# A change to a kernel

A Trainium2 kernel in raw Bass. Each change is traced through the code before it is run; then its result is given, and at the end why.

## The inputs

From the reference program:

~~~python
D_MODEL = 1024
BATCH = 1
SEQ = 256
DEPTH = 2
N_HEADS_A = 8
HEAD_DIM_A = 64
KV_LATENT = 256
IDX_HEADS = 8
IDX_DIM = 64
TOPK_MAX = 256
Q_BLOCK = 128
SSM_D_INNER = 1024
SSM_HEADS = 16
SSM_HEAD_DIM = SSM_D_INNER // SSM_HEADS
SSM_GROUPS = 2
SSM_STATE = 128
SSM_CONV = 4
SSM_CHUNK = 128
SC_WIDTH = D_MODEL
SC_CONV = 3
D_FF = -(-8 * D_MODEL // (3 * 256)) * 256
EPS = 1e-6
A_SIZES = (N_HEADS_A * HEAD_DIM_A, KV_LATENT, IDX_HEADS * IDX_DIM, IDX_DIM, IDX_HEADS)
B_SIZES = (SSM_D_INNER, SSM_D_INNER + 2 * SSM_GROUPS * SSM_STATE, SSM_HEADS)
D_IN_EVEN = sum(A_SIZES) + sum(B_SIZES)
D_OUT_EVEN = N_HEADS_A * HEAD_DIM_A + SSM_D_INNER
DEPTH_2 = 1
HEAD_DIM = 64
FOX_HEADS = 8
SWA_HEADS = 8
SWA_KV_HEADS = 2
SWA_GROUP = SWA_HEADS // SWA_KV_HEADS
WINDOW = 128
ROPE_THETA = 10000.0
N_GROUPS = 8
EXPERTS_PER_GROUP = 8
N_EXPERTS = N_GROUPS * EXPERTS_PER_GROUP
TOP_K = 2
D_EXPERT = D_MODEL // 2
MOE_BLOCK = 128
FOX_W = FOX_HEADS * HEAD_DIM
N_IN = sum(IN_SPLITS)
def setup_inputs(seed=0):
    out = dict(first_inputs(seed))
    for name, value in second_inputs(seed + 1).items():
        if name != "x":
            out[name + "_2"] = value
    return out
def setup_inputs(seed=0):
    import zlib
    import numpy as np
    out = dict(_drawn_inputs(seed))
    spreads = {}
    factors = {'l0_kv_norm': 5.283,
     'l1_ffn_norm': 3.944,
     'b_gate_2': 8.0,
     'attn_sinks_2': 5.156,
     'b_group_2': 8.0,
     'b_expert_2': 7.894,
     'l0_conv_b': 2.671,
     'l0_ssm_norm': 3.369}
    for name, (base, spread) in spreads.items():
        noise = np.random.default_rng([zlib.crc32(name.encode()), seed]).standard_normal(out[name].shape)
        drawn = base * np.exp(spread * noise) if base else spread * noise
        out[name] = __import__('jax').numpy.asarray(drawn.astype(out[name].dtype))
    for name, factor in factors.items():
        out[name] = (out[name] * factor).astype(out[name].dtype)
    return out
~~~

## The kernel

This version passes the check below. Parts that the changes do not touch are left out, as marked.

~~~python
from contextlib import ExitStack
import numpy as np
import concourse.bass as bass
from concourse import mybir
F32 = mybir.dt.float32
F32R = mybir.dt.float32r
I32 = mybir.dt.int32
ALU = mybir.AluOpType
ACT = mybir.ActivationFunctionType
AX_X = mybir.AxisListType.X
P = 128
T = 256
NT = T // P
D = 1024
KD = D // P
EPS = 1e-6
# ... lines 17 to 29 left out
N_GROUPS = 8
PER_GROUP = 8
N_EXPERTS = 64
D_EXPERT = 512
NE = D_EXPERT // P
CAP = 64
SLOTS = 6
SLOT = 4096
HI_SLOTS = 4
# ... lines 39 to 66 left out
        self.sem = {"act": act_drained, "dve": dve_drained}
# ... lines 68 to 73 left out
        bank = self.cursor % 8
# ... lines 75 to 88 left out
        for name, before in pairs:
# ... lines 90 to 115 left out
        before = self.place[name][1]
        if before is None or before not in self.info:
            return None
        return self.drained(before)
class WeightRing:
# ... lines 121 to 124 left out
        self.last = [None] * SLOTS
        self.unit = {}
    def add(self, name, n_dma, release, slot=None):
        if slot is None:
            slot, self.next = self.next % SLOTS, self.next + 1
        before = self.last[slot]
        self.dmas[slot] += n_dma
        self.unit[name] = (slot, before, 16 * self.dmas[slot])
        self.last[slot] = release
# ... lines 134 to 136 left out
    def landed(self, name):
        slot, _, value = self.unit[name]
# ... lines 139 to 145 left out
    def add(self, name, words, release, at=None):
# ... lines 147 to 158 left out
        last = {}
# ... lines 160 to 165 left out
        self.eng, self.sem, self.base = eng, sem, 0
# ... lines 167 to 170 left out
def program(nc, d, out):
    with ExitStack() as ctx:
        def sb(name, shape, dt=F32):
            return ctx.enter_context(nc.sbuf_tensor(name, shape, dt))
        def sem(name):
            return ctx.enter_context(nc.semaphore(name))
# ... lines 177 to 180 left out
        norm_row = sb("norm_row", [P, D])
        stat = sb("stat", [P, STAT])
        w_router = sb("w_router", [P, KD, 72])
        with ExitStack() as float32_names:
            ring, xn, xnT, arena = [float32_names.enter_context(nc.sbuf_tensor(name, shape, F32)) for name, shape in (
                ("ring", [P, SLOTS, SLOT]), ("xn", [P, NT, D]), ("xnT", [P, KD, T]), ("arena", [P, ARENA]))]
        ring_r = [sb(f"ring_r{i}", [P, SLOT], F32R) for i in range(SLOTS)]
# ... lines 188 to 203 left out
        def few(*shape):
            v = part(stat, stat_at[0], shape)
            stat_at[0] += int(np.prod(shape))
            return v
        def c(name, a=None, b=None):
            at, width = AT[name]
            a, b = (0, width) if a is None else (a, a + 1 if b is None else b)
            return small[:, at + a:at + b]
        ident, tri, strict, ones = c("ident"), c("tri"), c("strict"), c("ones")
# ... lines 213 to 216 left out
        ss, mean, rstd = few(8, NT), few(8, NT), few(8, NT)
# ... lines 218 to 245 left out
        sp = few(7, NT * 16)
# ... lines 247 to 279 left out
        y_lo = carve(D, of=arena_r)
        last_hi, first_w_hi, second_w_hi = (carve(SLOT, of=arena_r) for _ in range(HI_SLOTS - 1))
        sel_g = carve(NT, P)
        sel_gT = carve(T, of=arena_r)
        h_raw = carve(2, 2, D_EXPERT)
        act_e, mid_e = carve(NE, CAP), carve(NE, CAP)
        hT = carve(3, NE, P, of=arena_r)
        w_hi = [first_w_hi, second_w_hi, carve(SLOT, of=arena_r), last_hi]
        fold_g = part(w_router[:, :, :].rearrange("p a b -> p (a b)"), 0, (PER_GROUP, CAP))
        xg, y_hi = part(stream_r, KD * T, (KD, P)), part(stream_r, KD * T + KD * P, (D,))
        stat_at[0] = 48
        r_log = few(NT, 72)
        g_max, g_exp, g_sum, g_w = few(NT), few(NT, 8), few(NT), few(NT)
        g_eq, g_first, g_hot_9 = few(NT, 8), few(NT), few(NT, 9)
        g_hot = g_hot_9[:, :, 0:8]
        e_all, e_sel = few(NT, 64), few(NT, 8)
        e_m1, e_eq1, e_f1, e_hot1 = few(NT), few(NT, 8), few(NT), few(NT, 8)
        e_rest, e_m2, e_eq2, e_f2, e_hot2 = few(NT, 8), few(NT), few(NT, 8), few(NT), few(NT, 8)
# ... lines 298 to 303 stand in the diff
        f_high, f_low, gain4_ready, ffn_scaled = sem("f_high"), sem("f_low"), sem("gain4_ready"), sem("ffn_scaled")
        root12_ready, fox_gates = sem("root12_ready"), sem("fox_gates")
        landed = [sem(f"landed{i}") for i in range(SLOTS)]
        tile_ready, act_drained, dve_drained = sem("tile_ready"), sem("act_drained"), sem("dve_drained")
        dve_step, pool_step = sem("dve_step"), sem("pool_step")
        squares, rstd_ready, xn_ready = sem("squares"), sem("rstd_ready"), sem("xn_ready")
# ... lines 310 to 331 left out
        x_final, scaled_ready = sem("x_final"), sem("scaled_ready")
        y_gated = sem("y_gated")
        r_sub, r_exp, r_gate, r_pass = sem("r_sub"), sem("r_exp"), sem("r_gate"), sem("r_pass")
        e_masked = sem("e_masked")
        x_rows, m_sel, m_xg, m_xg_hi, m_xg_lo = sem("x_rows"), sem("m_sel"), sem("m_xg"), sem("m_xg_hi"), sem("m_xg_lo")
        m_gate_mm, m_sel_turned, m_selT, m_gate = sem("m_gate_mm"), sem("m_sel_turned"), sem("m_selT"), sem("m_gate")
        m_hi, m_lo, m_unit, m_silu, m_h = sem("m_hi"), sem("m_lo"), sem("m_unit"), sem("m_silu"), sem("m_h")
# ... lines 339 to 344 stand in the diff
        def plan_norm(n):
            for j in range(4):
                O.add(f"norm{n}_{j}", "dve" if n in SPLIT_NORMS or j % 2 else "act")
        def plan_attention(kinds, others):
# ... lines 349 to 452 left out
        W = WeightRing(landed)
        S = SplitOrder(W, w_high, w_low)
        for n, last, width, at in (("misc", "ik", N_MISC, HIGH_IN), ("iq", "iq1", 512, None), ("q", "q1", 512, None),
                                   ("xb0", "xb1", 512, HIGH_IN), ("kv", "v1", 0, None), ("xb1", "xb3", 512, None),
                                   ("xb2", "xb5", 512, HIGH_IN), ("z0", "z10", 512, None),
                                   ("z1", "z11", 512, None)):
# ... lines 459 to 487 left out
        for i, (n, last, width) in enumerate((("fq", "fq1", 512), ("fk", "fk1", 512), ("fv", "fv1", 512),
                                              ("misc2", "misc2_1", 264), ("sq", "sq1", 512), ("gf0", "gf1", 512),
                                              ("gf1", "gf3", 512), ("gs0", "gs1", 512), ("gs1", "gs3", 512))):
# ... lines 491 to 496 left out
        MOE = []
        for e in range(PER_GROUP):
            MOE += [("w1", e), ("w3", e)] + ([("w2", e - 2)] if 2 <= e < PER_GROUP - 2 else [])
        MOE += [("w2", e) for e in range(PER_GROUP - 4, PER_GROUP)]
        FOLD_AT = {MOE.index(("w3", e)) + 1: e for e in range(PER_GROUP)}
        TURN_AT = {MOE.index(("w3", e)) + 2: e for e in range(PER_GROUP)}
        SEND_AT, SELT_AT, SELECT_AT, GATHER_AT, GATHERED_AT = 1, 3, 8, 19, 22
        assert len(MOE) == 3 * PER_GROUP and len(MOE) % SLOTS == 0
        MOE_SLOT = [(W.next + u) % SLOTS for u in range(len(MOE))]
        MOE_BEFORE = [W.last[s] for s in MOE_SLOT[:SLOTS]]
# ... lines 507 to 512 stand in the diff
            return bank(name)[:, 0:2 * w].rearrange("p (a b) -> p a b", a=2)
        block = ctx.enter_context(nc.Block())
        def high_half(name):
            _, at, slot, _, words, _ = S.unit[name]
            if at is None:
                return ring_r[slot][:, 0:words]
# ... lines 519 to 523 left out
        NORMS = {0: 0, 1: 1, 2: 2, 3: 3, "first": 4, 4: 5, 5: 6, "last": 7}
# ... lines 525 to 529 left out
        H1_BANK, H3_BANK, Y_BANK, T_BANK, SMALL_BANK, XG_BANK, S_BANK = 0, 1, (4, 5), 6, 7, 3, (2, 3, 7, 4)
# ... lines 531 to 534 left out
        def _(sp):
            sp.dma_start(small[:, 0:N_FIRST], d["small"][:, 0:N_FIRST]).then_inc(small_in, 16)
            sp.dma_start(x[:, :, :], d["x"].rearrange("(a p) n -> p a n", p=P)).then_inc(x_in, 16)
            def load(name, *pieces):
                if W.vacated(name):
                    sp.wait_ge(*W.vacated(name))
                for dst, src in pieces:
                    sp.dma_start(dst, src).then_inc(landed[W.slot(name)], 16)
# ... lines 543 to 576 left out
            sp.dma_start(norm_row[:, :], d["final_norm"].to_broadcast([P, D])).then_inc(row_in, 16)
# ... lines 578 to 590 left out
            sp.wait_ge(x_final, NT)
            sp.dma_start(norm_row[:, :], d["moe_norm"].to_broadcast([P, D])).then_inc(row_in, 16)
            def expert_load(kind, e, u):
                slot = MOE_SLOT[u]
                sp.dma_start(ring[:, slot, :], d[kind][bass.ds(e, 1)].rearrange("a p n -> p (a n)")).then_inc(landed[slot], 16)
            for u, (kind, e) in enumerate(PREFETCH):
                if MOE_BEFORE[u]:
                    sp.wait_ge(*MOE_BEFORE[u])
                expert_load(kind, e, u)
            sp.wait_ge(x_rows, NT)
            sp.dma_start(norm_row[:, :], d["final_norm2"].to_broadcast([P, D])).then_inc(row_in, 16)
            sp.wait_ge(r_pass, 1)
            passes = sp.value_load(passes_i[0:1, 0:1], min_val=1, max_val=T // CAP)
            def rest_of_group(n, g8):
                for u in range(SLOTS, NM):
                    kind, e = MOE[u]
                    sp.wait_ge(m_unit, n * NM + (u - SLOTS + 1))
                    expert_load(kind, g8 + e, u)
            def first_of_group(n, g8):
# ... lines 610 to 628 stand in the diff
            seen = [0]
            def begin(name):
                if O.bank_free(name):
                    pe.wait_ge(*O.bank_free(name))
            def end(name, ins):
# ... lines 634 to 673 left out
            def project_pair(dst, n_norm, u, columns_of):
                for k in range(KD):
                    pe.wait_ge(f_low, n_norm * KD + k + 1)
                    for m in range(2):
                        for i, (a, w) in enumerate(hi_lo_passes(xnT_r, XN_LO[n_norm], *u)):
                            at = columns_of(k, m)
                            last = mm(dst[:, m * T:(m + 1) * T], w[:, at:at + P], a[:, k, :],
                                      start=(k == 0 and i == 0 and m == 0), stop=(k == KD - 1 and i == 2),
                                      skip_group_check=True)
# ... lines 683 to 708 left out
            def out_rows(name, src_hi, src_lo, n, ready=()):
                for tc, h in RES:
                    begin(f"{name}_{tc}{h}")
                for kc in range(4 * n):
                    u_hi, u_lo = halves(f"{name}w{kc // 4}")
# ... lines 714 to 787 left out
            def ffn(n, before):
# ... lines 789 to 795 left out
                def gate_up_row(b, slot, m, k):
                    u_hi, u_lo = unit(b, slot)
                    at = (m * KD + k) * P
                    mm(gu[b % 2][m], u_hi[:, at:at + P], both_halves[:, :, k, :], start=(k == 0), stop=(k == KD - 1),
                       skip_group_check=True)
                    return mm(gu[b % 2][m][:, 1, :], u_lo[:, at:at + P], xnT_r[:, k, :], start=False, stop=(k == KD - 1),
                              skip_group_check=True)
# ... lines 803 to 981 left out
            def out0_part(kc, lo, tokens_of=range(NT)):
                u_hi, u_lo = halves(f"out0w{kc // 4}")
# ... lines 984 to 1109 left out
            def branch_half(n, j, m):
                name, first = f"{n}{j}", 0 if n == "pf" else 4
                u_hi, u_lo = halves(n)
# ... lines 1113 to 1139 left out
            def out2_part(tiles, chunks):
                for tc, h in tiles:
                    for kc in chunks:
                        u_hi, u_lo = halves(f"out2w{kc // 4}")
# ... lines 1144 to 1185 left out
            occupy(6)
            pe.wait_ge(r_gate, 1)
            begin("rank")
            mm(bank("rank")[:, 0:8], strict, g_hot[:, 0, :], start=True, stop=True)
            mm(bank("rank")[:, 8:16], ones, g_hot[:, 0, :], start=True, stop=False)
# ... lines 1191 to 1204 stand in the diff
                last.then_inc(m_unit, 1)
            def fold(e, n):
                pe.wait_ge(m_raw, n * (2 * PER_GROUP) + (2 * e + 2))
                if e == 0:
                    pe.wait_ge(m_gate, n + 1)
                else:
                    pe.wait_ge(m_h, n * PER_GROUP + e)
                for i in range(2):
                    turn = c("fold") if i == 0 else fold_g[:, e, :]
                    for j in range(NE):
# ... lines 1215 to 1233 stand in the diff
                for k in range(KD):
                    for tc in range(NT):
                        last = mm(psum[:, XG_BANK, k * CAP:(k + 1) * CAP], xn[:, tc, k * P:(k + 1) * P], sel_g[:, tc, 0:CAP],
                                  start=(tc == 0), stop=(tc == NT - 1))
                last.then_inc(m_xg, 1)
            def gates_of(n):
                for tc in range(NT):
                    last = mm(psum[:, SMALL_BANK, 0:PER_GROUP], sel_g[:, tc, :], gate8[:, tc, :],
                              start=(tc == 0), stop=(tc == NT - 1))
                last.then_inc(m_gate_mm, 1)
            def turn_selection(n):
                pe.wait_ge(m_gate, n + 1)
                pe.wait_ge(m_scd, n * 4 + 2)
                for tc in range(NT):
                    last = nc.tensor.transpose(psum[:, SMALL_BANK, tc * P:(tc + 1) * P], sel_g[:, tc, :], ident)
                last.then_inc(m_sel_turned, 1)
            def send_back(n):
                for i, (tc, h) in enumerate(RES):
                    pe.wait_ge(m_y_lo, 2 * n + h)
                    for part_y in (y_hi, y_lo):
                        last = mm(psum[:, S_BANK[i], :], sel_gT[:, tc * P:(tc + 1) * P],
# ... lines 1255 to 1260 stand in the diff
            pe.wait_ge(r_pass, 1)
# ... lines 1262 to 1268 stand in the diff
                        if kind == "w2":
                            expert_out(u, n)
                        else:
                            expert_in(u, n)
                        if u == 0:
                            with pe.If(g < 1):
                                pe.wait_ge(r_gate, 2)
                                gates_of(n)
                        if u in FOLD_AT:
                            fold(FOLD_AT[u], n)
                        if u == SEND_AT:
                            with pe.If(g > 0):
                                send_back(n)
# ... lines 1282 to 1296 stand in the diff
            def square(n, source, dump=(xn[:, 0, :], xn[:, 1, :])):
                for tc in range(NT):
                    act.wait_ge(*source(tc))
                    A(dump[tc], x[:, tc, :], ACT.Square, accum_out=ss[:, NORMS[n], tc:tc + 1]).then_inc(squares, 1)
            def added(name):
                return lambda tc: O.drained(f"{name}_{tc}1")
            def norm_T(n):
                for j in (0, 2):
                    act.wait_ge(*O.ready(f"norm{n}_{j}"))
# ... lines 1306 to 1309 left out
            def norm_T_hi(n):
                for j in range(4):
                    act.wait_ge(*O.ready(f"norm{n}_{j}"))
# ... lines 1313 to 1316 left out
            def split(name):
                act.wait_ge(*W.landed(name))
# ... lines 1319 to 1321 left out
                A(hi, ring[:, W.slot(name), 0:hi.shape[-1]], ACT.Copy).then_inc(w_high, 1)
# ... lines 1323 to 1445 left out
            def square_group(i):
                cc, g = i // 2, i % 2
                act.wait_ge(y_gated, i + 1)
                A(xs[:, cc, g * 512:(g + 1) * 512], y_tok[:, cc, g * 512:(g + 1) * 512], ACT.Square,
                  accum_out=ssg[:, cc, g:g + 1]).then_inc(y_sq, 1)
            def group_hi(g):
                for j in (2 * g, 2 * g + 1):
                    act.wait_ge(*O.ready(f"yT{j}"))
                    for kk in range(2):
                        k = 2 * j + kk
                        last = A(mix_hi[:, 4 + k, :], bank(f"yT{j}")[:, kk * T:(kk + 1) * T], ACT.Copy,
                                 scale=c("ssm_norm", k))
# ... lines 1458 to 1540 left out
            def square_row(n, tc):
                act.wait_ge(*O.drained(f"out2_{tc}1"))
                A(xn[:, tc, :], x[:, tc, :], ACT.Square, accum_out=ss[:, NORMS[n], tc:tc + 1]).then_inc(squares, 1)
            square_row(5, 0)
            for tc, h in RES[:3]:
                name = f"norm5_{tc}{h}"
                act.wait_ge(*O.ready(name))
                A(xnT[:, 4 * h:4 * h + 4, tc * P:(tc + 1) * P], bank(name).rearrange("p (k t) -> p k t", k=4),
                  ACT.Copy).then_inc(act_drained, 1)
# ... lines 1550 to 1556 left out
            passes = act.value_load(passes_i[0:1, 0:1], min_val=1, max_val=T // CAP)
            def split_hi(u, n):
                at = u % NM
                act.wait_ge(landed[MOE_SLOT[at]], n * (16 * PER_SLOT) + (MOE_BASE[at] + 16 * (u // SLOTS + 1)))
                act.wait_ge(m_unit, n * NM + (u - HI_SLOTS + 1))
                A(w_hi[u % HI_SLOTS], ring[:, MOE_SLOT[at], :], ACT.Copy).then_inc(m_hi, 1)
            def gathered(n):
                act.wait_ge(m_xg, n + 1)
                A(xg[:, :, 0:CAP], psum[:, XG_BANK, :].rearrange("p (k c) -> p k c", k=KD), ACT.Copy).then_inc(m_xg_hi, 1)
# ... lines 1566 to 1606 stand in the diff
            step = Steps(dve, dve_step)
            def drain(name, ins):
                ins.then_inc(dve_drained, 1)
                dve.wait_ge(*O.drained(name))
            def norm(n):
                for j in (1, 3):
                    dve.wait_ge(*O.ready(f"norm{n}_{j}"))
                    for kk in range(2):
                        k = 2 * j + kk
                        last = V.tensor_scalar(xnT[:, k, :], bank(f"norm{n}_{j}")[:, kk * T:(kk + 1) * T], c(GAIN[n], k),
                                               None, ALU.mult)
                    last.then_inc(dve_drained, 1)
            def split(name):
# ... lines 1620 to 1622 left out
                V.tensor_tensor(ring_r[slot][:, 0:words], ring[:, slot, 0:words], hi, ALU.subtract).then_inc(w_low, 1)
            def norm_rows(n):
                for tc in range(NT):
                    dve.wait_ge(rstd_ready, tc + 1)
                    V.tensor_scalar(xn[:, tc, :], x[:, tc, :], rstd[:, NORMS[n], tc:tc + 1], None,
                                    ALU.mult).then_inc(xn_ready, 1)
            def norm_lo(n, pairs=range(4)):
                if n in (0, 4):
                    dve.wait_ge(*O.ready(f"norm{n}_3"))
                for j in pairs:
                    dve.wait_ge(x_high, 4 * n + j + 1)
                    for kk in range(2):
                        k = 2 * j + kk
                        V.scalar_tensor_tensor(XN_LO[n][:, k, :], bank(f"norm{n}_{j}")[:, kk * T:(kk + 1) * T], gain(n, k),
                                               xnT_r[:, k, :].bitcast(F32), ALU.mult, ALU.subtract).then_inc(f_low, 1)
# ... lines 1638 to 1641 left out
            def scaled_norm(n, done, row):
                dve.wait_ge(row_in, row)
                for tc in range(NT):
                    dve.wait_ge(rstd_ready, NT * NORMS[n] + tc + 1)
                    V.scalar_tensor_tensor(x[:, tc, :], x[:, tc, :], rstd[:, NORMS[n], tc:tc + 1], norm_row[:, :],
                                           ALU.mult, ALU.mult).then_inc(done, 1)
                    dve.wait_ge(done, tc + 1)
# ... lines 1649 to 1734 left out
            def ffn(n, after):
# ... lines 1736 to 1738 left out
                def hidden(i, b, rows_read=None):
                    j, b = i * FFN_RING + (n * NF + b + 1), b % 2
                    gate, up = gu[b]
                    dve.wait_ge(ffn_in, j)
                    V.tensor_reduce(gate_n[:, b, :], gate.rearrange("p i t -> p t i"), AX_X, ALU.add).then_inc(gate_summed, 1)
                    dve.wait_ge(gate_summed, j)
                    V.tensor_tensor(gate_n[:, b, :], gate_n[:, b, :], ffn_root, ALU.mult).then_inc(ffn_scaled, 1)
                    V.tensor_reduce(h_f[:, b, :], up.rearrange("p i t -> p t i"), AX_X, ALU.add).then_inc(up_summed, 1)
                    dve.wait_ge(up_summed, j)
                    V.tensor_tensor(h_f[:, b, :], h_f[:, b, :], ffn_root, ALU.mult).then_inc(up_scaled, 1)
                    dve.wait_ge(up_scaled, j)
                    dve.wait_ge(ffn_silu, j)
                    V.tensor_tensor(h_f[:, b, :], sg_f[:, b, :], h_f[:, b, :], ALU.mult).then_inc(h_made, 1)
                    dve.wait_ge(h_made, j)
                    if rows_read:
                        dve.wait_ge(ffn_part, rows_read)
                    V.tensor_copy(h_hi[:, b, :], h_f[:, b, :]).then_inc(h_rounded, 1)
                    dve.wait_ge(h_rounded, j)
                    V.tensor_tensor(h_lo[:, b, :], h_f[:, b, :], h_hi[:, b, :].bitcast(F32), ALU.subtract).then_inc(ffn_h, 1)
# ... lines 1758 to 1796 left out
            done = set()
# ... lines 1798 to 2026 left out
            def split_lo(u, n):
                dve.wait_ge(m_hi, n * NM + (u + 1))
                raw = ring[:, MOE_SLOT[u % NM], :]
                V.tensor_tensor(ring_r[MOE_SLOT[u % NM]][:, :], raw, w_hi[u % HI_SLOTS].bitcast(F32), ALU.subtract).then_inc(m_lo, 1)
# ... lines 2031 to 2082 left out
            step(V.tensor_tensor(rank8[:, :, :], bank("rank")[:, 0:16].rearrange("p (a b) -> p a b", a=NT), g_hot[:, :, :],
                                 ALU.mult))
            drain("rank", V.tensor_reduce(most, bank("rank")[:, 16:24], AX_X, ALU.max))
            step(V.tensor_reduce(rank, rank8[:, :, :], AX_X, ALU.add))
            def select(group, n):
                for tc in range(NT):
                    last = V.tensor_scalar(sel_g[:, tc, :].rearrange("p (a b) -> p a b", a=2),
                                           c("iota").unsqueeze(1).to_broadcast([P, 2, CAP]), rank[:, tc:tc + 1],
                                           g_hot_9[:, tc, bass.ds(group, 1)], ALU.is_equal, ALU.mult)
                last.then_inc(m_sel, 1)
# ... lines 2093 to 2100 left out
            V.tensor_tensor(e_d, e_m2, e_m1, ALU.subtract).then_inc(r_sub, 1)
            def gathered_lo(n):
                dve.wait_ge(m_xg_hi, n + 1)
                V.tensor_tensor(xg[:, :, CAP:P], psum[:, XG_BANK, :].rearrange("p (k c) -> p k c", k=KD),
                                xg[:, :, 0:CAP].bitcast(F32), ALU.subtract).then_inc(m_xg_lo, 1)
            def gates_in_fold(n):
                dve.wait_ge(m_gate_mm, n + 1)
                V.tensor_tensor(fold_g[:, :, :], c("fold").unsqueeze(1).to_broadcast([P, PER_GROUP, CAP]),
                                psum[:, SMALL_BANK, 0:PER_GROUP].unsqueeze(2).to_broadcast([P, PER_GROUP, CAP]),
                                ALU.mult).then_inc(m_gate, 1)
            dve.wait_ge(m_xg, 1)
            V.tensor_copy(xg[:, :, 0:CAP], psum[:, XG_BANK, :].rearrange("p (k c) -> p k c", k=KD)).then_inc(m_xg_hi, 1)
# ... lines 2113 to 2124 left out
            dve.wait_ge(r_pass, 1)
            passes = dve.value_load(passes_i[0:1, 0:1], min_val=1, max_val=T // CAP)
            split_lo(2, 0)
            def add_back(n):
                for i, (tc, h) in enumerate(RES):
# ... lines 2130 to 2183 stand in the diff
            step = Steps(pool, pool_step)
            def inverse_root(total_, mean_, out_, size, done):
                step(G.tensor_scalar(mean_, total_, 1.0 / size, EPS, ALU.mult, ALU.add))
                G.tensor_tensor(out_, mean_, c("half", 0), ALU.pow).then_inc(done, 1)
            def norm(n):
                for tc in range(NT):
                    r = NORMS[n]
                    pool.wait_ge(squares, NT * r + tc + 1)
                    inverse_root(ss[:, r, tc:tc + 1], mean[:, r, tc:tc + 1], rstd[:, r, tc:tc + 1], D, rstd_ready)
# ... lines 2193 to 2207 left out
            G.memset(xp[:, :, :, 0:3], 0.0).then_inc(pads_zero, 1)
# ... lines 2209 to 2237 left out
            G.tensor_tensor(by_head(xdt_end[:, :]), by_head(xdt[:, 0, :]), spread(end_exp), ALU.mult).then_inc(xdt_end_ready, 1)
# ... lines 2239 to 2253 left out
            for tc in range(NT):
# ... lines 2255 to 2263 left out
                step(G.tensor_tensor(v[:, :, 0, :], ra[:, :, 0, :], rb[:, :, 0, :], ALU.subtract))
                G.tensor_tensor(v[:, :, 1, :], ra[:, :, 1, :], rb[:, :, 1, :], ALU.add).then_inc(roped, 1)
                pool.wait_ge(roped, tc + 1)
            attention("fox")
            attention("swa")
            pool.wait_ge(router_in, 32)
            for k in range(KD):
# ... lines 2271 to 2277 stand in the diff
def layout(i):
    def by_partition(w):
        return w.reshape(-1, P, w.shape[-1]).transpose(1, 0, 2).reshape(P, -1)
    def chunked(w):
        return w.reshape(KD, P, NF, P).transpose(2, 1, 0, 3).reshape(NF, P, KD * P)
    def ffn_units(gate, up, down):
        return np.concatenate([chunked(gate), chunked(up), down.reshape(NF, P, D)], axis=2)
# ... lines 2285 to 2315 left out
    for name, (at, width) in AT.items():
# ... lines 2317 to 2355 left out
~~~

## The check

Each version is built for the chip and then run in the instruction-level simulator with its race detector on. The run must end, and the outputs must be finite and agree with the reference within bounds. A version can fail by a data race, a semaphore race, a deadlock, NaN or inf, wrong values, a read of memory that it has not written, or a refusal by the build. The simulator fills memory that was never written with NaN and refuses most reads of bytes that still belong to an earlier tile. The race detector takes semaphore waits and drains, with what follows from them, as order. Queue order serves between TensorE's matmuls and transposes, except in the row-tile case below; on another engine it does not order a compute instruction's write after an earlier compute instruction's read, whatever the distance. It also counts as data races, when nothing orders them, two engines on one PSUM bank and 32-partition quadrant, reads included; two matmuls from different row tiles of one tiling mode into one bank and quadrant; and two Pool instructions in which different Q7 cores both read or both write the same 16 partitions, the cores being counted from each operand's start partition. A wait on an engine's compute instruction covers its earlier compute instructions. Most reads of SBUF or PSUM bytes last written under another tensor's name are refused, padding included.

## Change 1, to the kernel above

~~~diff
--- before.py
+++ after.py
@@ -298,6 +298,7 @@
         e_d, e_x, e_den, e_w1, e_w2 = few(NT), few(NT), few(NT), few(NT), few(NT)
         gate8, rank8, rank = few(NT, 8), few(NT, 8), few(NT)
         most, passes_f = few(1), few(1)
+        last_ss, last_m = few(NT, 2), few(NT)
         psum = ctx.enter_context(nc.psum_tensor("psum", [P, 8, 512], F32))
         small_in, x_in, row_in, router_in = sem("small_in"), sem("x_in"), sem("row_in"), sem("router_in")
         router_gained = sem("router_gained")
@@ -339,6 +340,9 @@
         m_raw, m_fold, m_hT_hi, m_hT_lo = sem("m_raw"), sem("m_fold"), sem("m_hT_hi"), sem("m_hT_lo")
         m_y_hi, m_y_lo, m_sc, m_scd = sem("m_y_hi"), sem("m_y_lo"), sem("m_sc"), sem("m_scd")
         out_ready, out_sent = sem("out_ready"), sem("out_sent")
+        half_landed = [sem(f"half_landed{i}") for i in range(SLOTS)]
+        m_hi_half, m_lo_half, m_y_half = sem("m_hi_half"), sem("m_lo_half"), sem("m_y_half")
+        x_gained, out_scaled = sem("x_gained"), sem("out_scaled")
         O = PsumOrder(tile_ready, act_drained, dve_drained)
         SPLIT_NORMS = {0, 1, 2, 3, 4}
         RES = [(tc, h) for tc in range(NT) for h in range(2)]
@@ -507,6 +511,13 @@
         MOE_BASE = [W.dmas[s] * 16 for s in MOE_SLOT]
         PER_SLOT = len(MOE) // SLOTS
         NM = len(MOE)
+        N_HALVED = NM - SLOTS
+        HALF = [slice(0, SLOT // 2), slice(SLOT // 2, SLOT)]
+        AHEAD_FROM = 12
+        LAST_BANK = (2, 3, 7, 0)
+        BY_HALF = [(tc, h) for h in range(2) for tc in range(NT)]
+        def half_count(u, p):
+            return p * N_HALVED + (u - SLOTS + 1)
         def bank(name):
             return psum[:, O.bank(name), :]
         def bank2(name, w=T):
@@ -610,19 +621,29 @@
                 for u, (kind, e) in enumerate(PREFETCH):
                     sp.wait_ge(m_unit, n * NM + (NM - SLOTS + u + 1))
                     expert_load(kind, g8 + e, u)
+            def rest_in_halves(n, g8, p):
+                for u in range(SLOTS, NM):
+                    kind, e = MOE[u]
+                    slot = MOE_SLOT[u]
+                    sp.wait_ge(m_unit, n * NM + (u - SLOTS + 1))
+                    for at, half_in in zip(HALF, (half_landed[slot], landed[slot])):
+                        sp.dma_start(ring[:, slot, at], d[kind][g8 + e][:, at]).then_inc(half_in, 16)
             with sp.Fori(0, passes) as p:
                 with sp.Fori(0, N_GROUPS - 1) as g:
                     n = sp.snap(p * N_GROUPS + g)
                     rest_of_group(n, g * PER_GROUP)
                     first_of_group(n, g * PER_GROUP + PER_GROUP)
                 n = sp.snap(p * N_GROUPS + (N_GROUPS - 1))
-                rest_of_group(n, N_EXPERTS - PER_GROUP)
+                rest_in_halves(n, N_EXPERTS - PER_GROUP, p)
                 with sp.If(p + 1 < passes):
                     first_of_group(n, 0)
-            for tc in range(NT):
-                sp.wait_ge(out_ready, tc + 1)
-                sp.dma_start(out[tc * P:(tc + 1) * P, :], x[:, tc, :]).then_inc(out_sent, 16)
-            sp.wait_ge(out_sent, 16 * NT)
+            sp.wait_ge(out_ready, 2)
+            sp.dma_start(out[0:P, :], x[:, 0, :]).then_inc(out_sent, 16)
+            sp.wait_ge(out_ready, 3)
+            sp.dma_start(out[P:2 * P, 512:1024], x[:, 1, 512:1024]).then_inc(out_sent, 16)
+            sp.wait_ge(out_scaled, 1)
+            sp.dma_start(out[P:2 * P, 0:512], x[:, 1, 0:512]).then_inc(out_sent, 16)
+            sp.wait_ge(out_sent, 48)
         @block.tensor
         def _(pe):
             mm = nc.tensor.matmul
@@ -1191,14 +1212,20 @@
             mm(bank("rank")[:, 8:16], strict, g_hot[:, 1, :], start=False, stop=True)
             mm(bank("rank")[:, 16:24], ones, g_hot[:, 0, :], start=True, stop=False)
             end("rank", mm(bank("rank")[:, 16:24], ones, g_hot[:, 1, :], start=False, stop=True))
-            def expert_in(u, n):
+            def expert_in(u, n, p=None):
                 kind, e = MOE[u]
-                pe.wait_ge(m_lo, n * NM + (u + 1))
+                halved = p is not None and u >= SLOTS
+                if halved:
+                    pe.wait_ge(m_lo_half, half_count(u, p))
+                else:
+                    pe.wait_ge(m_lo, n * NM + (u + 1))
                 if e >= 1:
                     pe.wait_ge(m_raw, n * (2 * PER_GROUP) + (2 * e - (1 if kind == "w1" else 0)))
                 dst = psum[:, H1_BANK if kind == "w1" else H3_BANK, :]
                 u_hi, u_lo = w_hi[u % HI_SLOTS], ring_r[MOE_SLOT[u]]
                 for k in range(KD):
+                    if halved and k == KD // 2:
+                        pe.wait_ge(m_lo, n * NM + (u + 1))
                     for b in (u_hi, u_lo):
                         last = mm(dst, xg[:, k, :], b[:, k * D_EXPERT:(k + 1) * D_EXPERT], start=(k == 0 and b is u_hi),
                                   stop=(k == KD - 1 and b is u_lo))
@@ -1215,19 +1242,33 @@
                         last = mm(psum[:, T_BANK, (i * NE + j) * CAP:(i * NE + j + 1) * CAP],
                                   h_raw[:, e % 2, i, j * P:(j + 1) * P], turn, start=True, stop=True)
                 last.then_inc(m_fold, 1)
-            def expert_out(u, n):
+            def expert_out(u, n, p=None):
                 e = MOE[u][1]
-                pe.wait_ge(m_lo, n * NM + (u + 1))
+                halved = p is not None and u >= SLOTS
+                if halved:
+                    pe.wait_ge(m_lo_half, half_count(u, p))
+                else:
+                    pe.wait_ge(m_lo, n * NM + (u + 1))
                 pe.wait_ge(m_hT_lo, n * PER_GROUP + (e + 2))
                 if e == 0:
                     pe.wait_ge(m_scd, n * 4 + 2)
                 u_hi, u_lo = w_hi[u % HI_SLOTS], ring_r[MOE_SLOT[u]]
-                for j in range(NE):
+                def product(j, b, h):
+                    return mm(psum[:, Y_BANK[h], :], hT[:, e % 3, j, :], b[:, j * D + h * 512:j * D + (h + 1) * 512],
+                              start=(e == 0 and j == 0 and b is u_hi),
+                              stop=(e == PER_GROUP - 1 and j == NE - 1 and b is u_lo))
+                for j in range(NE // 2 if halved else NE):
                     for b in (u_hi, u_lo):
                         for h in range(2):
-                            last = mm(psum[:, Y_BANK[h], :], hT[:, e % 3, j, :], b[:, j * D + h * 512:j * D + (h + 1) * 512],
-                                      start=(e == 0 and j == 0 and b is u_hi),
-                                      stop=(e == PER_GROUP - 1 and j == NE - 1 and b is u_lo))
+                            last = product(j, b, h)
+                if halved:
+                    pe.wait_ge(m_lo, n * NM + (u + 1))
+                    for h in range(2):
+                        for j in range(NE // 2, NE):
+                            for b in (u_hi, u_lo):
+                                last = product(j, b, h)
+                        if u == NM - 1 and h == 0:
+                            last.then_inc(m_y_half, 1)
                 last.then_inc(m_unit, 1)
             def gather(n):
                 pe.wait_ge(m_sel, n + 1)
@@ -1255,6 +1296,20 @@
                                   part_y[:, h * 512:(h + 1) * 512],
                                   start=(part_y is y_hi), stop=(part_y is y_lo))
                     last.then_inc(m_sc, 1)
+            def residual_in_bank(i):
+                tc, h = RES[i]
+                mm(psum[:, LAST_BANK[i], :], ident, x[:, tc, h * 512:(h + 1) * 512], start=True, stop=False,
+                   skip_group_check=True)
+            def send_last(n):
+                for h in range(2):
+                    for part_y, ready in ((y_hi, (m_y_hi, 2 * n + (h + 1))), (y_lo, (m_y_lo, 2 * n + (h + 2)))):
+                        pe.wait_ge(*ready)
+                        for tc in range(NT):
+                            last = mm(psum[:, LAST_BANK[2 * tc + h], :], sel_gT[:, tc * P:(tc + 1) * P],
+                                      part_y[:, h * 512:(h + 1) * 512], start=False, stop=(part_y is y_lo),
+                                      skip_group_check=True)
+                            if part_y is y_lo:
+                                last.then_inc(m_sc, 1)
             occupy(5)
             pe.wait_ge(x_rows, NT)
             gather(0)
@@ -1262,7 +1317,7 @@
             passes = pe.value_load(passes_i[0:1, 0:1], min_val=1, max_val=T // CAP)
             occupy(3)
             with pe.Fori(0, passes) as p:
-                with pe.Fori(0, N_GROUPS) as g:
+                with pe.Fori(0, N_GROUPS - 1) as g:
                     n = pe.snap(p * N_GROUPS + g)
                     pe.wait_ge(m_xg_lo, n + 1)
                     for u, (kind, e) in enumerate(MOE):
@@ -1282,15 +1337,31 @@
                         if u == SELT_AT:
                             turn_selection(n)
                         if u == GATHER_AT:
-                            with pe.If(g < N_GROUPS - 1):
-                                pe.wait_ge(m_selT, n + 1)
-                                gather(n + 1)
-                                gates_of(n + 1)
-                n = pe.snap(p * N_GROUPS + N_GROUPS)
-                send_back(n)
+                            pe.wait_ge(m_selT, n + 1)
+                            gather(n + 1)
+                            gates_of(n + 1)
+                n = pe.snap(p * N_GROUPS + (N_GROUPS - 1))
+                pe.wait_ge(m_xg_lo, n + 1)
+                for u, (kind, e) in enumerate(MOE):
+                    if kind == "w2":
+                        expert_out(u, n, p)
+                    else:
+                        expert_in(u, n, p)
+                    if u in FOLD_AT:
+                        fold(FOLD_AT[u], n)
+                    if u == SEND_AT:
+                        send_back(n)
+                    if u == SELT_AT:
+                        turn_selection(n)
+                    if u in (8, 10, 12):
+                        pe.wait_ge(m_selT, n + 1)
+                        residual_in_bank((u - 8) // 2)
+                    if u == NM - 4:
+                        residual_in_bank(3)
+                send_last(n)
                 with pe.If(p + 1 < passes):
-                    pe.wait_ge(m_scd, n * 4 + 2)
-                    gather(n)
+                    pe.wait_ge(m_scd, n * 4 + 6)
+                    gather(n + 1)
         @block.scalar
         def _(act):
             A = nc.scalar.activation
@@ -1566,41 +1637,68 @@
             def selection(n):
                 act.wait_ge(m_sel_turned, n + 1)
                 A(sel_gT, psum[:, SMALL_BANK, 0:T], ACT.Copy).then_inc(m_selT, 1)
+            def halves_hi(u, n, p):
+                at = u % NM
+                slot = MOE_SLOT[at]
+                act.wait_ge(half_landed[slot], p * (16 * (PER_SLOT - 1)) + 16 * (u // SLOTS))
+                act.wait_ge(m_unit, n * NM + (u - HI_SLOTS + 1))
+                A(w_hi[u % HI_SLOTS][:, HALF[0]], ring[:, slot, HALF[0]], ACT.Copy).then_inc(m_hi_half, 1)
+                act.wait_ge(landed[slot], n * (16 * PER_SLOT) + (MOE_BASE[at] + 16 * (u // SLOTS + 1)))
+                A(w_hi[u % HI_SLOTS][:, HALF[1]], ring[:, slot, HALF[1]], ACT.Copy).then_inc(m_hi, 1)
+            def results(u, n):
+                kind, e = MOE[u]
+                if kind != "w2":
+                    act.wait_ge(m_unit, n * NM + (u + 1))
+                    A(h_raw[:, e % 2, 0 if kind == "w1" else 1, :], psum[:, H1_BANK if kind == "w1" else H3_BANK, :],
+                      ACT.Copy).then_inc(m_raw, 1)
+                if u in FOLD_AT:
+                    act.wait_ge(m_fold, n * PER_GROUP + (FOLD_AT[u] + 1))
+                    A(act_e.rearrange("p a b -> p (a b)"), psum[:, T_BANK, 0:NE * CAP], ACT.Silu).then_inc(m_silu, 1)
+                if u in TURN_AT:
+                    act.wait_ge(m_h, n * PER_GROUP + (TURN_AT[u] + 1))
+                    A(hT[:, TURN_AT[u] % 3, :, 0:CAP], mid_e[:, :, :], ACT.Copy).then_inc(m_hT_hi, 1)
+                if u == SELT_AT:
+                    selection(n)
+            def result_hi(i):
+                A(y_hi[:, i * 512:(i + 1) * 512], psum[:, Y_BANK[i], :], ACT.Copy).then_inc(m_y_hi, 1)
             with act.Fori(0, passes) as p:
-                with act.Fori(0, N_GROUPS) as g:
+                with act.Fori(0, N_GROUPS - 1) as g:
                     n = act.snap(p * N_GROUPS + g)
-                    for u, (kind, e) in enumerate(MOE):
-                        if kind != "w2":
-                            act.wait_ge(m_unit, n * NM + (u + 1))
-                            A(h_raw[:, e % 2, 0 if kind == "w1" else 1, :], psum[:, H1_BANK if kind == "w1" else H3_BANK, :],
-                              ACT.Copy).then_inc(m_raw, 1)
-                        if u in FOLD_AT:
-                            act.wait_ge(m_fold, n * PER_GROUP + (FOLD_AT[u] + 1))
-                            A(act_e.rearrange("p a b -> p (a b)"), psum[:, T_BANK, 0:NE * CAP], ACT.Silu).then_inc(m_silu, 1)
-                        if u in TURN_AT:
-                            act.wait_ge(m_h, n * PER_GROUP + (TURN_AT[u] + 1))
-                            A(hT[:, TURN_AT[u] % 3, :, 0:CAP], mid_e[:, :, :], ACT.Copy).then_inc(m_hT_hi, 1)
-                        if u == SELT_AT:
-                            selection(n)
+                    for u in range(NM):
+                        results(u, n)
                         if u == GATHERED_AT:
-                            with act.If(g < N_GROUPS - 1):
-                                gathered(n + 1)
-                        if u + HI_SLOTS < NM:
+                            gathered(n + 1)
+                        if u < NM - 1:
                             split_hi(u + HI_SLOTS, n)
-                        elif u < NM - 1:
-                            with act.If(n + 1 < passes * N_GROUPS):
-                                split_hi(u + HI_SLOTS, n)
                     act.wait_ge(m_unit, n * NM + NM)
                     for i in range(2):
-                        A(y_hi[:, i * 512:(i + 1) * 512], psum[:, Y_BANK[i], :], ACT.Copy).then_inc(m_y_hi, 1)
-                    with act.If(n + 1 < passes * N_GROUPS):
-                        split_hi(NM - 1 + HI_SLOTS, n)
-                n = act.snap(p * N_GROUPS + N_GROUPS)
+                        result_hi(i)
+                    split_hi(NM - 1 + HI_SLOTS, n)
+                n = act.snap(p * N_GROUPS + (N_GROUPS - 1))
+                for u in range(NM):
+                    results(u, n)
+                    if u + HI_SLOTS < SLOTS:
+                        split_hi(u + HI_SLOTS, n)
+                    elif u + HI_SLOTS < AHEAD_FROM:
+                        halves_hi(u + HI_SLOTS, n, p)
+                    if AHEAD_FROM <= u + 2 < NM:
+                        halves_hi(u + 2, n, p)
+                act.wait_ge(m_y_half, p + 1)
+                result_hi(0)
+                act.wait_ge(m_unit, n * NM + NM)
+                result_hi(1)
                 with act.If(p + 1 < passes):
-                    gathered(n)
-            for tc in range(NT):
-                act.wait_ge(m_scd, passes * (4 * N_GROUPS) + 2 * tc)
-                A(xn[:, tc, :], x[:, tc, :], ACT.Square, accum_out=ss[:, NORMS["last"], tc:tc + 1]).then_inc(squares, 1)
+                    for u in range(NM, NM + HI_SLOTS):
+                        split_hi(u, n)
+                    gathered(n + 1)
+            n = act.snap(passes * (4 * N_GROUPS))
+            for i, (tc, h) in enumerate(RES):
+                act.wait_ge(m_sc, n + (BY_HALF.index((tc, h)) + 1))
+                A(xn[:, tc, h * 512:(h + 1) * 512], psum[:, LAST_BANK[i], :], ACT.Square,
+                  accum_out=last_ss[:, tc, h:h + 1]).then_inc(squares, 1)
+            act.wait_ge(x_gained, 1)
+            act.wait_ge(rstd_ready, NT * NORMS["last"] + 2)
+            A(x[:, 1, 0:512], h_raw[:, 0, 0, :], ACT.Copy, scale=rstd[:, NORMS["last"], 1:2]).then_inc(out_scaled, 1)
         @block.vector
         def _(dve):
             V = nc.vector
@@ -2130,54 +2228,83 @@
                     dve.wait_ge(m_sc, n * 4 + (i + 1))
                     part_x = x[:, tc, h * 512:(h + 1) * 512]
                     V.tensor_tensor(part_x, part_x, psum[:, S_BANK[i], :], ALU.add).then_inc(m_scd, 1)
+            def halves_lo(u, n, p):
+                slot = MOE_SLOT[u % NM]
+                for at, rounded, done in zip(HALF, ((m_hi_half, half_count(u, p)), (m_hi, n * NM + (u + 1))), (m_lo_half, m_lo)):
+                    dve.wait_ge(*rounded)
+                    V.tensor_tensor(ring_r[slot][:, at], ring[:, slot, at], w_hi[u % HI_SLOTS][:, at].bitcast(F32),
+                                    ALU.subtract).then_inc(done, 1)
+            def hidden(u, n):
+                if u in FOLD_AT:
+                    dve.wait_ge(m_hT_lo, n * PER_GROUP + (FOLD_AT[u] + 1))
+                    dve.wait_ge(m_silu, n * PER_GROUP + (FOLD_AT[u] + 1))
+                    V.tensor_tensor(mid_e[:, :, :], psum[:, T_BANK, NE * CAP:2 * NE * CAP].rearrange("p (a b) -> p a b", a=NE),
+                                    act_e[:, :, :], ALU.mult).then_inc(m_h, 1)
+                if u in TURN_AT:
+                    e_t = TURN_AT[u]
+                    dve.wait_ge(m_hT_hi, n * PER_GROUP + (e_t + 1))
+                    V.tensor_tensor(hT[:, e_t % 3, :, CAP:P], mid_e[:, :, :], hT[:, e_t % 3, :, 0:CAP].bitcast(F32),
+                                    ALU.subtract).then_inc(m_hT_lo, 1)
+            def result_lo(i, n):
+                at = slice(i * 512, (i + 1) * 512)
+                dve.wait_ge(m_y_hi, n * 2 + (i + 1))
+                V.tensor_tensor(y_lo[:, at], psum[:, Y_BANK[i], :], y_hi[:, at].bitcast(F32), ALU.subtract).then_inc(m_y_lo, 1)
             with dve.Fori(0, passes) as p:
                 n = dve.snap(p * N_GROUPS)
                 with dve.If(p > 0):
+                    dve.wait_ge(m_sc, n * 4 + 4)
+                    for i, (tc, h) in enumerate(RES):
+                        V.tensor_copy(x[:, tc, h * 512:(h + 1) * 512], psum[:, LAST_BANK[i], :]).then_inc(m_scd, 1)
                     dve.wait_ge(m_sel_turned, n)
                     select(0, n)
                     gathered_lo(n)
-                with dve.Fori(0, N_GROUPS) as g:
+                with dve.Fori(0, N_GROUPS - 1) as g:
                     n = dve.snap(p * N_GROUPS + g)
-                    for u, (kind, e) in enumerate(MOE):
+                    for u in range(NM):
                         if u == 0:
                             with dve.If(g < 1):
                                 gates_in_fold(n)
-                        if u + 3 < NM:
-                            split_lo(u + 3, n)
-                        else:
-                            with dve.If(n + 1 < passes * N_GROUPS):
-                                split_lo(u + 3, n)
-                        if u in FOLD_AT:
-                            dve.wait_ge(m_hT_lo, n * PER_GROUP + (FOLD_AT[u] + 1))
-                            dve.wait_ge(m_silu, n * PER_GROUP + (FOLD_AT[u] + 1))
-                            V.tensor_tensor(mid_e[:, :, :], psum[:, T_BANK, NE * CAP:2 * NE * CAP].rearrange("p (a b) -> p a b", a=NE),
-                                            act_e[:, :, :], ALU.mult).then_inc(m_h, 1)
-                        if u in TURN_AT:
-                            e_t = TURN_AT[u]
-                            dve.wait_ge(m_hT_hi, n * PER_GROUP + (e_t + 1))
-                            V.tensor_tensor(hT[:, e_t % 3, :, CAP:P], mid_e[:, :, :], hT[:, e_t % 3, :, 0:CAP].bitcast(F32),
-                                            ALU.subtract).then_inc(m_hT_lo, 1)
+                        split_lo(u + 3, n)
+                        hidden(u, n)
                         if u == SEND_AT:
                             with dve.If(g > 0):
                                 add_back(n)
                         if u == SELECT_AT:
-                            with dve.If(g < N_GROUPS - 1):
-                                dve.wait_ge(m_sel_turned, n + 1)
-                                select(g + 1, n)
+                            dve.wait_ge(m_sel_turned, n + 1)
+                            select(g + 1, n)
                         if u == GATHERED_AT:
-                            with dve.If(g < N_GROUPS - 1):
-                                gathered_lo(n + 1)
-                                gates_in_fold(n + 1)
+                            gathered_lo(n + 1)
+                            gates_in_fold(n + 1)
                     for i in range(2):
-                        at = slice(i * 512, (i + 1) * 512)
-                        dve.wait_ge(m_y_hi, n * 2 + (i + 1))
-                        V.tensor_tensor(y_lo[:, at], psum[:, Y_BANK[i], :], y_hi[:, at].bitcast(F32),
-                                        ALU.subtract).then_inc(m_y_lo, 1)
-                n = dve.snap(p * N_GROUPS + N_GROUPS)
-                V.tensor_scalar(rank, rank, float(CAP), None, ALU.subtract).then_inc(scaled_ready, 1)
-                dve.wait_ge(scaled_ready, p + (1 + NT))
-                add_back(n)
-            scaled_norm("last", out_ready, 48)
+                        result_lo(i, n)
+                n = dve.snap(p * N_GROUPS + (N_GROUPS - 1))
+                for u in range(NM):
+                    if u + 3 < SLOTS:
+                        split_lo(u + 3, n)
+                    elif u + 3 < AHEAD_FROM:
+                        halves_lo(u + 3, n, p)
+                    hidden(u, n)
+                    if u == SEND_AT:
+                        add_back(n)
+                    if u == SELECT_AT:
+                        V.tensor_scalar(rank, rank, float(CAP), None, ALU.subtract).then_inc(scaled_ready, 1)
+                        dve.wait_ge(scaled_ready, p + (1 + NT))
+                    if AHEAD_FROM <= u + 2 < NM:
+                        halves_lo(u + 2, n, p)
+                for i in range(2):
+                    result_lo(i, n)
+                with dve.If(p + 1 < passes):
+                    for u in range(NM, NM + 3):
+                        split_lo(u, n)
+            last = NORMS["last"]
+            dve.wait_ge(row_in, 48)
+            dve.wait_ge(squares, NT * last + 3)
+            V.tensor_tensor(h_raw[:, 0, 0, :], psum[:, LAST_BANK[2], :], norm_row[:, 0:512], ALU.mult).then_inc(x_gained, 1)
+            for tc, h in ((0, 0), (0, 1), (1, 1)):
+                at = slice(h * 512, (h + 1) * 512)
+                dve.wait_ge(rstd_ready, NT * last + tc + 1)
+                V.scalar_tensor_tensor(x[:, tc, at], psum[:, LAST_BANK[2 * tc + h], :], rstd[:, last, tc:tc + 1],
+                                       norm_row[:, at], ALU.mult, ALU.mult).then_inc(out_ready, 1)
         @block.gpsimd
         def _(pool):
             G = nc.gpsimd
@@ -2271,7 +2398,14 @@
                 last = G.tensor_scalar(w_router[:, k, :], w_router[:, k, :], c("moe_norm", k), None, ALU.mult)
             last.then_inc(router_gained, 1)
             norm(5)
-            norm("last")
+            for tc in range(NT):
+                r = NORMS["last"]
+                pool.wait_ge(squares, NT * r + 2 * tc + 1)
+                step(G.tensor_scalar(last_m[:, tc:tc + 1], last_ss[:, tc, 0:1], 1.0 / D, EPS, ALU.mult, ALU.add))
+                pool.wait_ge(squares, NT * r + 2 * tc + 2)
+                step(G.tensor_scalar(mean[:, r, tc:tc + 1], last_ss[:, tc, 1:2], 1.0 / D, last_m[:, tc:tc + 1], ALU.mult,
+                                     ALU.add))
+                G.tensor_tensor(rstd[:, r, tc:tc + 1], mean[:, r, tc:tc + 1], c("half", 0), ALU.pow).then_inc(rstd_ready, 1)
 IN_NAMES = ["small", "x", "positions", "w_router", "in_w", "misc", "kv_up", "out_w0", "ffn0",
             "l1_in", "out_w1", "ffn1", "final_norm", "w_in2", "misc2", "proj", "out_w2",
             "moe_norm", "final_norm2", "w1", "w3", "w2"]
~~~

### Trace

1. Hunks in order.
- `last_ss`, `last_m`: 6 more words in `stat`.
- New semaphores: `half_landed` (6), `m_hi_half`, `m_lo_half`, `m_y_half`, `x_gained`, `out_scaled`.
- Constants: `HALF`, `AHEAD_FROM`=12, `LAST_BANK`=(2,3,7,0), `BY_HALF`, `half_count`.
- SP: the last group of a pass loads units 6..23 in halves; output goes out in three DMAs.
- PE: halved `expert_in`/`expert_out`, `residual_in_bank`, `send_last`, last group peeled.
- ACT: `halves_hi`, `results`, peeled group, squares from PSUM, one scaled half row.
- DVE: `halves_lo`, `hidden`, `result_lo`, peeled group, copies bank to `x`, new final norm.
- Pool: last norm from two half sums.

2. Unit numbers. `MOE` gives w1/w3 of e=0..2 at 0..5, w2_0 at 6, w1_3, w3_3, w2_1 at 7..9, then 10..12, 13..15, 16..19 (w1_6 to w3_7), and w2_4..7 at 20..23. `FOLD_AT` keys are 2,4,6,9,12,15,18,20; `TURN_AT` keys are 3,5,7,10,13,16,19,21.

3. Is each last-group unit split exactly once? In g=6, ACT does `split_hi(u + HI_SLOTS)` to 26 and then 27, so units 0..3 are ready. The peeled loop gives 4,5 at u=0,1; 6..11 at u=2..7; 12..23 at u=10..21. DVE has 24..26 from g=6, then 3,4,5; 6..11 at u=3..8; 12..23 at u=10..21. Each occurs once, and the counts of `m_hi` and `m_lo` stay 24 per group.

4. Do the half counts match? `half_landed[slot]` rises 3 times a pass. ACT waits `p*48 + 16*(u//6)`: 16 at u=6, 48 at u=23, 64 at p=1, u=6. `m_hi_half` is 18p+1 at u=6 and 18p+18 at u=23. The second half alone raises `landed`, 16 per unit, so the old values hold. The halves use separate semaphores, so no partial completion count can be filled by the other.

5. Can PE or DVE read a half too early? For w1/w3, k<4 covers columns below 2048; for w2, j<2 does too. PE waits `m_lo_half` first and `m_lo` before the rest. DVE writes `ring_r` half 0 while ACT may read `ring` half 1: disjoint bytes. ACT's read of half 0 is closed by `m_hi_half`. The `w_hi` slot is free by `m_unit >= 24n+u-3`, and raw slot reuse by SP's `m_unit >= 24n+u-5`.

6. Does the delayed schedule deadlock? Unit 12: ACT after `results(10)` needs unit 10, and DVE after `hidden(10)` needs `m_hT_hi` from ACT's same step. PE meanwhile runs unit 11, whose split DVE made at u=8. Unit 14: DVE after `hidden(12)` needs fold(4), issued after unit 12; it waits m_raw for unit 11 and `m_h` from `hidden(9)`. Unit 23: `hidden(21)` needs `hidden(20)`, hence fold(7) after unit 20. PE can always reach these, so nothing cycles.

7. hT slot reuse at turn 21 (e=7 over e=4, read by unit 20): ACT waits no unit there. It waits `m_h` 8, which follows `m_silu`, `m_fold` and fold(7), after unit 20 on PE. Covered.

8. Initial values of `m_sc` and `m_scd` lie in left-out lines. `add_back(1)` waits 5..8 after four increments, so `m_sc` starts at 4. The removed ACT waits `32P + 2*tc` fit an `m_scd` start of 2, with 4n+2 meaning all four banks are added. Then `m_scd, n*4+6` at n=7 is 34, all four copies done. `m_sc` is 32P before the final `send_last`; ACT waits 32P+1..+4 through `BY_HALF`, in the order of increments.

9. Residual banks. Bank 2 at u=8: is `x` final and the bank free? `add_back(n)` runs at DVE u=1, and unit 8's `m_lo_half` comes from DVE u=5, so it follows. Bank 3 likewise. Bank 7 also holds the turned selection, read by ACT, and `m_selT, n+1` covers it. Bank 0 was last read by ACT at unit 18; fold(7) at u=20 waits `m_raw` 16 before `residual_in_bank(3)`. None is Y bank 4 or 5. Each start clears only its own bank, and the later matmuls use `start=False`, so the Trainium skill's PSUM page gives accumulation onto the residual. Source is fp32 identity times fp32 `x`.

10. `m_y_half`: h=0's last product raises it, then PE writes bank 5 only. ACT reads bank 4, then bank 5 after `m_unit`. DVE reads each after `m_y_hi`. `send_last` waits `m_y_hi` 2n+h+1 and `m_y_lo` 2n+h+2; old waits of 2n+h at the next group imply a start of 1 for `m_y_lo`, so the counts agree.

11. Next pass. DVE waits `m_sc` 4n+4 (36 at n=8), copies four banks, selects, then PE's gather overwrites bank 3 after both `m_scd` and `m_sel`. PE's first write to bank 0 or 7 follows `m_xg_lo`, later than the copies on DVE. The copy replaces `x` because the bank already contains it.

12. `rank` is lowered at u=8 of the peeled group. The last select using it was in g=6; since then DVE has waited on `m_xg_hi`, which follows that select through `m_sel` and PE. The next select is behind `scaled_ready`, p+3 as before.

13. Final norm. ACT squares banks 2,3,7,0. DVE takes bank 7 at `squares` +3 while ACT reads bank 0, and takes 2 and 3 after rstd of tc=0. It takes bank 0 after rstd of tc=1, which needs square +4. Pool waits +1,+2 and +3,+4, and its dependent operations pass through `step`. `last_m` and `last_ss` are written before being read.

14. `h_raw[:, 0, 0, :]` is overwritten after ACT's squares, which follow PE's folds; ACT reads it after `x_gained`. Halves of `x` are written by different engines at disjoint columns. SP waits `out_ready` 2 and 3 and `out_scaled` 1, and three DMAs reach 48. The square dump into `xn` follows the last gather through `m_sc`.

15. Legality: each new DVE operation has one PSUM tensor input, Pool touches only SBUF, ACT scale is `[P,1]`. `stat` ends at word 534 by the printed sizes; `STAT` is in left-out lines, as is the total semaphore count, so neither shows a refusal.

16. The riskiest new access is the residual matmul into bank 0 amid the running group, closed by fold(7)'s `m_raw` wait. Every other suspicion met a wait too, leaving only the unseen `STAT` and semaphore totals. The forecast is a pass.

Verdict before the run: it passes the check (chance of passing: 82 in 100).

### Result

The version passed the check. It also gave the right result on a Trainium2 chip.

## Why change 1 passed

A near version failed with a data race:

~~~text
PsumBankConflict: PSUM bank conflict (core 0): Activation READ(psum) and the earlier DVE READ(psum) both use PSUM bank 7, partitions 0-31, and nothing orders them: the earlier instruction is DVE instruction #1404 and engine Activation is only synchronized with DVE instructions through #1403.
Prior Instruction I-9883 : DVE TensorTensor wait:S[m_sc]>=R[DVE_tmp_9880] out=[dt.float32@arena_set+13824:[[22016, 128], [1, 512]]] in=[dt.float32@psum_set+3584:[[4096, 128], [1, 512]], dt.float32@norm_row_set:[[1024, 128], [1, 512]]] op=AluOpType.mult  update:S[x_gained]++1
[cut]
~~~

From that version to this one:

~~~diff
--- before.py
+++ after.py
@@ -2299,7 +2299,6 @@
             last = NORMS["last"]
             dve.wait_ge(row_in, 48)
-            dve.wait_ge(m_sc, passes * (4 * N_GROUPS) + (BY_HALF.index((1, 0)) + 1))
+            dve.wait_ge(squares, NT * last + 3)
             V.tensor_tensor(h_raw[:, 0, 0, :], psum[:, LAST_BANK[2], :], norm_row[:, 0:512], ALU.mult).then_inc(x_gained, 1)
-            dve.wait_ge(m_sc, passes * (4 * N_GROUPS) + 4)
             for tc, h in ((0, 0), (0, 1), (1, 1)):
                 at = slice(h * 512, (h + 1) * 512)
~~~

The tail could most easily have broken where Activation and DVE both read PSUM bank 7. `RES[2]` is (1, 0), so `LAST_BANK[2]` is 7. Activation squares that bank, and DVE multiplies the same bank by `norm_row`. In this version `dve.wait_ge(squares, NT * last + 3)` waits for 17. Activation raises `squares` in `RES` order, so the third increment is its bank 7 read. It then goes on to bank 0.

The near version waited on `m_sc` at 32·passes + 2, since `BY_HALF.index((1, 0))` is 1. That count shows only that PE had finished the bank. Activation's square of bank 7 waits for the same count, and its place in the queue puts it behind the bank 3 square, which waits for 32·passes + 3. Neither wait covers DVE's read of bank 7, so nothing ordered the two reads. The message names this pair: the DVE TensorTensor that raises `x_gained`, and an Activation read on bank 7, partitions 0-31. The PSUM page and the check both count read against read as a conflict.

The dropped `m_sc` wait for 4 costs nothing. DVE's reads of banks 2 and 3 need `rstd_ready` 15, which Pool reaches after `squares` 16. Its bank 0 read needs `rstd_ready` 16, reached after `squares` 18, the last square.

The trace in hindsight. The forecast was right. Step 13 decided it: "DVE takes bank 7 at `squares` +3 while ACT reads bank 0", with banks 2, 3 and 0 closed through the rstd waits.

Step 15 is false in "each new DVE operation has one PSUM tensor input": `halves_lo` and the `rank` subtraction have none, so the true statement is at most one. Step 8's "in the order of increments" holds for `BY_HALF` and the increments of `send_last`, but not for Activation's waits: it walks `RES`, so they run +1, +3, +2, +4. Each wait still names the right increment for its bank.

Step 16 named bank 0's residual matmul as riskiest; the near run failed at bank 7's tail reads instead.

Step 8's starts (`m_sc` 4, `m_scd` 2) and step 10's start of 1 for `m_y_lo` were inferred from waits, as their setting lines are left out. The inferences recount correctly. The pass settles the doubts over `STAT` and the semaphore total in step 15.

To carry over. When a change lets two engines read one PSUM bank and quadrant directly, check that the second reader's waits cover the first reader's read (by its own completion count, say, or by a count raised behind a wait on it), not only the producer's write; and check that count against the order in which the first reader walks the banks.
